# A change to a kernel

A Trainium2 kernel in Tile for eight cores. Each change is traced through the code before it is run; then its result is given, and at the end why.

## The inputs

From the reference program:

~~~python
D_MODEL = 1024
BATCH = 1
SEQ = 1024
DEPTH = 1
N_ATTN_HEADS = 8
ATTN_HEAD_DIM = 64
N_KV_GROUPS = 2
Q_LORA_RANK = 256
N_IDX_HEADS = 8
IDX_HEAD_DIM = 64
TOPK_MAX = 256
Q_BLOCK = 128
N_BUCKETS = 32
MAX_DISTANCE = 128
N_REC_HEADS = 4
REC_HEAD_DIM = 128
CHUNK = 64
FFN_HIDDEN = -(-8 * D_MODEL // (3 * 256)) * 256
ATTN_WIDTH = N_ATTN_HEADS * ATTN_HEAD_DIM
KV_WIDTH = N_KV_GROUPS * ATTN_HEAD_DIM
IDX_Q_WIDTH = N_IDX_HEADS * IDX_HEAD_DIM
REC_WIDTH = N_REC_HEADS * REC_HEAD_DIM
IN_SPLITS = [Q_LORA_RANK, KV_WIDTH, KV_WIDTH, IDX_HEAD_DIM, N_IDX_HEADS,
             REC_WIDTH, REC_WIDTH, REC_WIDTH, REC_WIDTH, 2 * D_MODEL]
IN_WIDTH = sum(IN_SPLITS)
IN_POINTS = [int(p) for p in np.cumsum(IN_SPLITS)[:-1]]
EPS = 1e-6
kernel_name = "hybrid_dsa_hgrn2_gated_block"
_drawn_inputs = setup_float32
def setup_float32(seed: int = 0) -> dict:
    key = jax.random.key(0)
    ks = jax.random.split(key, 20)
    f32 = jnp.float32
    def w(k, shape, fan_in):
        return jax.random.normal(k, shape, f32) * (fan_in ** -0.5)
    def gain(k, shape):
        return 1.0 + 0.02 * jax.random.normal(k, shape, f32)
    return {
        "x": jax.random.normal(ks[0], (BATCH, SEQ, D_MODEL), f32),
        "c": jax.random.normal(ks[1], (BATCH, D_MODEL), f32),
        "w_ada": w(ks[2], (DEPTH, D_MODEL, 6 * D_MODEL), D_MODEL),
        "b_ada": 0.02 * jax.random.normal(ks[3], (DEPTH, 6 * D_MODEL), f32),
        "norm1_w": gain(ks[4], (DEPTH, D_MODEL)),
        "w_in": w(ks[5], (DEPTH, D_MODEL, IN_WIDTH), D_MODEL),
        "q_norm_w": gain(ks[6], (DEPTH, Q_LORA_RANK)),
        "w_uq": w(ks[7], (DEPTH, Q_LORA_RANK, ATTN_WIDTH), Q_LORA_RANK),
        "w_uq_idx": w(ks[8], (DEPTH, Q_LORA_RANK, IDX_Q_WIDTH), Q_LORA_RANK),
        "rel_bias": 0.5 * jax.random.normal(ks[9], (N_BUCKETS, N_ATTN_HEADS), f32),
        "lb_logits": 0.5 * jax.random.normal(ks[10], (DEPTH + 1, REC_WIDTH), f32),
        "rec_norm_w": gain(ks[11], (DEPTH, REC_HEAD_DIM)),
        "w_branch_attn": w(ks[12], (DEPTH, ATTN_WIDTH, D_MODEL), ATTN_WIDTH),
        "w_branch_rec": w(ks[13], (DEPTH, REC_WIDTH, D_MODEL), REC_WIDTH),
        "w_out": w(ks[14], (DEPTH, D_MODEL, D_MODEL), D_MODEL),
        "norm2_w": gain(ks[15], (DEPTH, D_MODEL)),
        "w_ffn_gate": w(ks[16], (DEPTH, D_MODEL, FFN_HIDDEN), D_MODEL),
        "w_ffn_up": w(ks[17], (DEPTH, D_MODEL, FFN_HIDDEN), D_MODEL),
        "w_ffn_down": w(ks[18], (DEPTH, FFN_HIDDEN, D_MODEL), FFN_HIDDEN),
        "final_norm_w": gain(ks[19], (D_MODEL,)),
    }
def setup_float32(seed=0):
    import zlib
    import numpy as np
    out = dict(_drawn_inputs(seed))
    spreads = {}
    factors = {'norm1_w': 5.87,
     'q_norm_w': 8.0,
     'lb_logits': 5.801,
     'rec_norm_w': 8.0,
     'norm2_w': 15.811,
     'final_norm_w': 7.777,
     'rel_bias': 6.254}
    for name, (base, spread) in spreads.items():
        noise = np.random.default_rng([zlib.crc32(name.encode()), seed]).standard_normal(out[name].shape)
        drawn = base * np.exp(spread * noise) if base else spread * noise
        out[name] = __import__('jax').numpy.asarray(drawn.astype(out[name].dtype))
    for name, factor in factors.items():
        out[name] = (out[name] * factor).astype(out[name].dtype)
    return out
def setup_inputs():
    return {k: jnp.asarray(v).astype(jnp.bfloat16) for k, v in setup_float32(0).items()}
~~~

## The kernel

This version passes the check below. Parts that the changes do not touch are left out, as marked.

~~~python
import math
import numpy as np
import concourse.bass as bass
from concourse import mybir
from concourse.replica_groups import get_cc_xor_peer_info
BF = mybir.dt.bfloat16
F16 = mybir.dt.float16
F32 = mybir.dt.float32
U8 = mybir.dt.uint8
ALU = mybir.AluOpType
AF = mybir.ActivationFunctionType
AX = mybir.AxisListType
P = 128
NC = 8
D = 1024
EPS = 1e-6
NEG = -1e30
HID = 2816
NBIS = 9
BIG = 2.0 ** 100
GROUPS = [list(range(8))]
LN_SET = "natural_log_exp_and_others"
SILU_SET = "silu_and_others"
LEVELS = [64, 32, 16, 8, 4, 2, 1]
def input_shard_spec():
    return {"x": (None, ("core_a", "core_b", "hbm"), None)}
def t5_bucket_np(n):
    n = np.asarray(n, np.int64)
    nf = np.maximum(n, 1).astype(np.float32)
    large = 16 + (np.log(nf / np.float32(16)) / np.float32(math.log(8.0)) * np.float32(16)).astype(np.int32)
    large = np.minimum(large, 31)
    return np.where(n < 16, n, large)
def host_tables():
# ... lines 34 to 63 left out
    for c in range(NC):
# ... lines 65 to 73 left out
        pc[c, :, 80:88] = np.arange(1, 9)[None, :]
        pc[c, :, 88:96] = np.where(np.arange(8) < 7 - c, -1e28, 0.0)[None, :]
    t["pc"] = pc
    return t
def kernel(tc, ins, outs):
    nc = tc.nc
    V, S, G, T, SP = nc.vector, nc.scalar, nc.gpsimd, nc.tensor, nc.sync
# ... lines 81 to 87 left out
    with ExitStack() as es:
        cp = es.enter_context(tc.sbuf_pool(name="cp", bufs=1))
        wp = es.enter_context(tc.sbuf_pool(name="wp", bufs=8))
        wk = es.enter_context(tc.sbuf_pool(name="wk", bufs=2))
        pb = es.enter_context(tc.psum_pool(name="pb", bufs=4))
        pa = es.enter_context(tc.psum_pool(name="pa", bufs=2))
        ps = es.enter_context(tc.psum_pool(name="ps", bufs=1))
        dr = es.enter_context(tc.tile_pool(name="dr", bufs=1, space=bass.MemoryType.DRAM))
        bulk = []
        gate = None
        PACE = 3
        def ld(dst, src):
            i = SP.dma_start(dst, src)
            if len(bulk) >= PACE:
                tc.add_manual_dep(i.ins, bulk[-PACE].ins.name, mybir.DependencyInfo(mybir.DependencyClass.Sync, mybir.DependencyReason.DATA), reason="pace")
            if gate is not None:
                tc.add_manual_dep(i.ins, gate.ins.name, mybir.DependencyInfo(mybir.DependencyClass.Sync, mybir.DependencyReason.DATA), reason="gate")
            bulk.append(i)
        def after(i, j):
            tc.add_manual_dep(i.ins, j.ins.name, mybir.DependencyInfo(mybir.DependencyClass.NoSync, mybir.DependencyReason.DATA), reason="order")
        class Gated:
            def __init__(self, eng, ref):
                self.eng, self.ref = eng, ref
            def __getattr__(self, name):
                f = getattr(self.eng, name)
                def call(*a, **k):
                    i = f(*a, **k)
                    after(i, self.ref)
                    return i
                return call
        rows = cp.tile([P, P], BF, name="rows")
        V.memset(rows[:], 0.0)
        crow = cp.tile([8, P], BF, name="crow")
        xs = cp.tile([P, D], BF, name="xs")
        S.dma_start(xs[:], ins["x"][0, :, :])
        eye = cp.tile([P, 2, P], F16, name="eye")
# ... lines 124 to 131 left out
        def wchunk(name):
            return wp.tile([P, 4096], BF, name=name, tag="w")
        pid_sp = SP.partition_id()
        pid_v = V.partition_id()
        pidt = cp.tile([P, 8], BF, name="pidt")
# ... lines 137 to 141 left out
        identb = cp.tile([P, P], BF, name="identb")
        V.tensor_copy(identb[:], ident)
        negb = cp.tile([P, P], BF, name="negb")
        V.tensor_scalar(negb[:], ident, NEG, None, op0=ALU.mult)
        win = ins["w_in"][0, :, :].rearrange("(k p) n -> p k n", p=P)
        wqkv = wchunk("wqkv")[:].rearrange("p (k n) -> p k n", k=8)
        wkx = cp.tile([P, 8, 72], BF, name="wkx")
        ld(wqkv[:, :, 256:512], win[:, :, 256:512])
        ld(wkx[:], win[:, :, 512:584])
        wuq = cp.tile([P, 2, 512], BF, name="wuq", tag="WU")
        wui = cp.tile([P, 2, 512], BF, name="wui", tag="WI")
# ... lines 153 to 155 left out
        lbl = cp.tile([1, 2, 512], BF, name="lbl", tag="X2")
        SP.dma_start(lbl[:], ins["lb_logits"][:, :].unsqueeze(0))
        pmone = cp.tile([1, 2, P], BF, name="pmone")
        V.memset(pmone[:, 0], 1.0)
        V.memset(pmone[:, 1], -1.0)
        pc = cp.tile([P, 96], F32, name="pc")
        ld(pc[:], d_pc[bass.ds(pid_sp, 1), :, :].rearrange("a p n -> (a p) n"))
        relb = cp.tile([32, 8], BF, name="relb")
        G.dma_start(relb, ins["rel_bias"][:, :])
        oh = cp.tile([32, 384], F16, name="oh")
        G.dma_start(oh[:], d_oh[:, :])
        def halves(v, src, kk):
            h = kk // 2
            ld(v[:, 0:h], src[:, 0:h])
            ld(v[:, h:kk], src[:, h:kk])
        def wcols(name, src, c0, n):
            v = wchunk(name)[:, 0:8 * n].rearrange("p (k n) -> p k n", k=8)
            halves(v, src[:, :, c0:c0 + n], 8)
            return v
        def wrows(name, src, r0, kk):
            v = wchunk(name)[:, 0:kk * 1024].rearrange("p (k n) -> p k n", k=kk)
            halves(v, src[r0:r0 + P * kk, :].rearrange("(k p) n -> p k n", p=P), kk)
            return v
        cols = cp.tile([P, 80], F32, name="cols")
        colc = ps.tile([P, 8], BF, name="colc", tag="fil")
        T.transpose(colc[:], crow[:], identb[0:8, 0:8])
        ccol = cp.tile([P, 8], F32, name="ccol")
        V.tensor_copy(ccol[:], colc[:])
        cs = cp.tile([P, 8], F32, name="cs")
        V.tensor_scalar(cs[:], ccol[:], -44.0, None, op0=ALU.max)
        S.activation(cs[:], cs[:], AF.Exp, scale=-1.0)
        S.activation(cs[:], cs[:], AF.Ln, bias=1.0)
        S.activation(cs[:], cs[:], AF.Exp, scale=-1.0)
        V.tensor_mul(cs[:], cs[:], ccol[:])
        cact = cp.tile([P, 8, 2], F16, name="cact")
        V.tensor_copy(cact[:, :, 0], cs[:])
        V.tensor_tensor(cact[:, :, 1], cs[:], cact[:, :, 0], op=ALU.subtract)
        def gather(every, mine, stream):
            with tc.collective(replica_groups=GROUPS, shared_outs=[every[:]], sems=1, stream=stream) as cc:
                (recv,) = cc.sems
                cc.remote_dma_broadcast_einops(every[:], mine[:], remote_sem=recv, repeat="R p f -> S p R f")
                cc.wait_inc(recv, 16, acquire=[every[:]])
        rot = cp.tile([P, 16, 3, P], F16, name="rot", tag="R")
        wkd = cp.tile([P, 8, 2, 64], BF, name="wkd")
        msk = cp.tile([P, D], F32, name="msk", tag="A")
        G.iota(msk[:], [[1, D]], base=0, channel_multiplier=0, allow_small_or_imprecise_dtypes=True)
        pmA = ps.tile([P, 2, 2], F32, name="pmA", tag="sm")
# ... lines 203 to 205 left out
        mmA = cp.tile([P, 2], F32, name="mmA")
        mmA_i = V.tensor_reduce(mmA[:], pmA[:], axis=AX.X, op=ALU.add)
        modA = cp.tile([P, 8, 2], F32, name="modA")
# ... lines 209 to 213 left out
        def gather_mod(both, ref):
            mine = cp.tile([P, 4], F32, name="mineB")
            mine_i = G.tensor_tensor(mine[:], both[:, :, 0], both[:, :, 1], op=ALU.add)
            after(mine_i, ref)
            every = cp.tile([P, 8, 4], F32, name="modB")
            gather(every, mine[:], "B")
            return every, mine_i
        colp = ps.tile([P, P], BF, name="colp", tag="sm")
        T.transpose(colp[:], rows[:], identb[:])
        cols_i = V.tensor_copy(cols[:], colp[:, 0:80])
        def warm(n, pool, tag, ref):
            w = pool.tile([P, 512], F32, name="warm", tag=tag)
            for _ in range(n):
                after(T.matmul(w[:], lhsT=identb[:], rhs=xs[:, 0:512], start=True, stop=True), ref)
        warm(3, pb, "big", pmA_i)
        epst = cp.tile([P, 2], F32, name="epst")
        V.memset(epst[:, 0:1], EPS)
        V.memset(epst[:, 1:2], 0.5 * math.log(D))
        def rstd_of(ssum, n, name, width=1):
            r = cp.tile([P, width], F32, name=name)
            S.activation(r[:], ssum, AF.Ln, scale=1.0 / n, bias=epst[:, 0:1])
            S.activation(r[:], r[:], AF.Exp, scale=-0.5)
            return r
        def rstd_sum(part, last, name):
            r = cp.tile([P, 1], F32, name=name)
            S.activation(r[:], last, AF.Ln, bias=part)
            S.activation(r[:], r[:], AF.Exp, scale=-0.5, bias=epst[:, 1:2])
            return r
        junk = cp.tile([P, D], BF, name="junk")
        ss1 = cp.tile([P, 1], F32, name="ss1")
        S.activation(junk[:], xs[:], AF.Square, accum_out=ss1[:])
        r1 = rstd_of(ss1[:], D, "r1")
        dg1 = cp.tile([P, P], F16, name="dg1", tag="DG")
        after(cols_i, V.tensor_scalar(dg1[:], ident, r1[:], None, op0=ALU.mult))
        tlast = [None]
        def transT(name, src, dg):
            out = [None] * 8
            for g, (k0, k1) in enumerate(((5, 8), (0, 4), (4, 5))):
                t = (ps if g == 2 else pa).tile([P, k1 - k0, P], F32, name=f"{name}{g}", tag="fil" if g == 2 else "acc")
                for k in range(k0, k1):
                    tlast[0] = T.matmul(t[:, k - k0, :], lhsT=src[:, k * P:(k + 1) * P], rhs=dg, start=True, stop=True)
                    out[k] = t[:, k - k0, :]
            return out
        xnT = transT("xnT", xs, dg1[:])
        mA = cp.tile([P, 16], F32, name="mA")
# ... lines 259 to 261 left out
        a1 = cp.tile([P, 8], F32, name="a1")
        V.scalar_tensor_tensor(a1[:], mA[:, 8:16], 1.0, cols[:, 8:16], op0=ALU.add, op1=ALU.mult)
        KO = (5, 0, 6, 1, 7, 2, 3, 4)
        def modT(name, src, a, b):
            t0 = cp.tile([P, 5, P], F16, name=name + "a", tag="Ha")
            t1 = cp.tile([P, 3, P], F16, name=name + "b", tag="Hb")
            out = []
            for k in range(8):
                t = (t0 if k < 5 else t1)[:, k % 5, :]
                out.append(t)
            for k in KO:
                if k < 5:
                    vi = V.tensor_scalar(out[k], src[k], a[:, k:k + 1], b[:, k:k + 1], op0=ALU.mult, op1=ALU.add)
                else:
                    i = S.activation(out[k], src[k], AF.Identity, bias=b[:, k:k + 1], scale=a[:, k:k + 1])
            return out, i, vi
        hT, _, hT_i = modT("hT", xnT, a1, mA)
        def projT(out, w, c0, n, src=hT, nk=8):
            for k in KO:
                T.matmul(out, lhsT=w[:, k, c0:c0 + n], rhs=src[k], start=(k == KO[0]), stop=(k == KO[-1]))
        wuih = cp.tile([P, 2, 512], F16, name="wuih")
        wuqh = cp.tile([P, 2, 512], F16, name="wuqh")
        for w, wh in ((wui, wuih), (wuq, wuqh)):
            for k in range(2):
                i = V.tensor_scalar(wh[:, k, :], w[:, k, :], cols[:, 72 + k:73 + k], None, op0=ALU.mult)
                after(i, hT_i)
        kv_mine = cp.tile([P, 3, P], F16, name="kv_mine")
        kv_all = cp.tile([P, 8, 384], F16, name="kv_all", tag="U")
        warm(2, pb, "big", tlast[0])
        pk = pa.tile([P, 3, P], F32, name="pk", tag="acc")
# ... lines 292 to 298 left out
        ET = mybir.EngineType
        man = tc.manual_schedule(engines={ET.PE, ET.Activation, ET.DVE})
        man.__enter__()
        pq = pa.tile([P, 264], F32, name="pq", tag="acc")
# ... lines 303 to 307 left out
        lbp = ps.tile([P, 512], F32, name="lbp", tag="sm")
        for a in range(2):
            T.matmul(lbp[:], lhsT=pmone[:, a], rhs=lbl[:, a], start=(a == 0), stop=(a == 1))
        pbv = ps.tile([8, 384], F32, name="pbv", tag="fil")
        T.matmul(pbv[:], lhsT=relb, rhs=oh[:], start=True, stop=True)
        cqn = cp.tile([P, 256], F16, name="cqn")
        cqn_i = V.tensor_copy(cqn[:], pq[:, 0:256])
        ssq = cp.tile([P, 1], F32, name="ssq")
        S.activation(junk[:, 0:256], pq[:, 0:256], AF.Square, accum_out=ssq[:])
        bv = cp.tile([8, 384], F16, name="bv")
        S.copy(bv[:], pbv[:])
        wi = cp.tile([P, 8], F32, name="wi")
        V.tensor_copy(wi[:], pq[:, 256:264])
        wab = cp.tile([P, 8], F32, name="wab")
        wmx = cp.tile([P, 1], F32, name="wmx")
        sgn = cp.tile([P, 8], F32, name="sgn")
        V.tensor_scalar(sgn[:], wi[:], 0.0, 2.0, op0=ALU.is_ge, op1=ALU.mult)
        V.tensor_scalar(sgn[:], sgn[:], -1.0, None, op0=ALU.add)
        cqT_p = pa.tile([P, 2, P], F16, name="cqT_p", tag="acc")
        for k in range(2):
            T.transpose(cqT_p[:, k, :], cqn[:, k * P:(k + 1) * P], ident)
        cqT = cp.tile([P, 2, P], F16, name="cqT")
        cqT_i = V.tensor_copy(cqT[:], cqT_p[:])
        rq_ = rstd_of(ssq[:], 256, "rq_")
        c44 = cp.tile([P, 1], F32, name="c44")
        G.memset(c44[:], 44.0)
        lbb = cp.tile([P, 2, 512], F32, name="lbb", tag="LB")
        lb, lb1 = lbb[:, 0, :], lbb[:, 1, :]
        def nat(w, name, tag, pool=ps):
            p = pool.tile([P, 512], F32, name=name, tag=tag)
            for k in range(8):
                T.matmul(p[:], lhsT=hT[k], rhs=w[:, k, :], start=(k == 0), stop=(k == 7))
            return p
        def sigm1(out, src):
            S.activation(out, src, AF.Relu, bias=c44[:])
        def sigm2(out):
            S.activation(out, out, AF.Exp, scale=-1.0, bias=c44[:])
            S.activation(out, out, AF.Ln, bias=1.0)
            S.activation(out, out, AF.Exp, scale=-1.0)
        def sigm_ops(out, src):
            return [lambda: sigm1(out, src),
                    lambda: S.activation(out, out, AF.Exp, scale=-1.0, bias=c44[:]),
                    lambda: S.activation(out, out, AF.Ln, bias=1.0),
                    lambda: S.activation(out, out, AF.Exp, scale=-1.0)]
        lbs = sigm_ops(lb, lbp[:])
        lbs[0]()
        lbs[1]()
        V.tensor_mul(wab[:], wi[:], sgn[:])
        dsg = cp.tile([P, 8, P], F16, name="dsg")
        def dsg_op(h):
            return (G if h % 2 else V).tensor_scalar(dsg[:, h, :], ident, sgn[:, h:h + 1], None, op0=ALU.mult)
        dsg_op(0)
        V.tensor_reduce(wmx[:], wab[:], axis=AX.X, op=ALU.max)
        dsg_op(2)
        V.tensor_scalar(wmx[:], wmx[:], 8.0, 1e-30, op0=ALU.mult, op1=ALU.max)
        dsg_op(4)
        V.reciprocal(wmx[:], wmx[:])
        dsg_op(6)
        rq8 = cp.tile([P, 1], F32, name="rq8")
        V.tensor_scalar(rq8[:], rq_[:], 0.125, None, op0=ALU.mult)
        V.tensor_scalar(wab[:], wab[:], wmx[:], rq_[:], op0=ALU.mult, op1=ALU.mult)
        for h in (1, 3, 5, 7):
            dsg_i = dsg_op(h)
        warm(1, pb, "big", hT_i)
        pqi = pa.tile([P, 8, 64], F32, name="pqi", tag="acc")
        for k in range(2):
            T.matmul(pqi[:].rearrange("p a b -> p (a b)"), lhsT=cqT[:, k, :], rhs=wuih[:, k, :], start=(k == 0), stop=(k == 1))
        pqn = pb.tile([P, 512], F32, name="pqn", tag="big")
        for k in range(2):
            T.matmul(pqn[:], lhsT=cqT[:, k, :], rhs=wuqh[:, k, :], start=(k == 0), stop=(k == 1))
        prf = ps.tile([P, 512], F32, name="prf", tag="fil")
        for k in range(3):
            T.matmul(prf[:], lhsT=hT[k], rhs=wrf[:, k, :], start=(k == 0), stop=False)
        qis = cp.tile([P, 8, 64], F16, name="qis")
        V.tensor_tensor(qis[:], pqi[:], wab[:].unsqueeze(2).to_broadcast([P, 8, 64]), op=ALU.mult)
        qn = cp.tile([P, 4, 2, 64], F16, name="qn", tag="WH")
        S.activation(qn[:].rearrange("p b g d -> p g b d"), pqn[:].rearrange("p (g b d) -> p g b d", g=2, b=4), AF.Copy, scale=rq8[:])
        lbs[2]()
        lbs[3]()
        qiT_p = pa.tile([P, 4, P], F16, name="qiT_p", tag="acc")
# ... lines 388 to 390 left out
        qT_p = ps.tile([P, 4, P], F16, name="qT_p", tag="sm")
        for b in range(4):
            T.transpose(qT_p[:, b, :], qn[:, b].rearrange("p g d -> p (g d)"), ident)
        qT = cp.tile([P, 2, 4, P], F16, name="qT")
        after(G.memset(qT[64:128, 0], 0.0), dsg_i)
        after(G.memset(qT[0:64, 1], 0.0), dsg_i)
        qiT = cp.tile([P, 4, P], F16, name="qiT")
# ... lines 398 to 400 left out
        bvd = dr.tile([8, 384], F16, name="bvd")
        after(G.dma_start(bvd[:], bv[:]), dsg_i)
        nb = cp.tile([P, 8, 256], F16, name="nb")
        src = bvd[:]
        G.dma_start(nb[:], bass.AP(tensor=src.tensor, offset=src.offset, ap=[[1, P], [384, 8], [1, 256]]))
        kva = kv_all[:].rearrange("p r (a b) -> p r a b", a=3)
        rot_i = V.tensor_copy(rot[:, bass.ds(7 - pid_v, 8), 2, :], kva[:, :, 2, :])
        V.tensor_copy(rot[:, bass.ds(7 - pid_v, 8), 0:2, :], kva[:, :, 0:2, :])
        gate = cqn_i
        cmat = cp.tile([P, 9, P], F16, name="cmat")
# ... lines 411 to 413 left out
        mlev = cp.tile([P, 8, 32], U8, name="mlev")
# ... lines 415 to 422 left out
        fg = cp.tile([P, 512], F32, name="fg", tag="F2")
        Pm = cp.tile([P, 4, P], F16, name="Pm")
        Pc = cp.tile([P, 4, 32], F16, name="Pc")
        after(G.memset(Pm[:], 0.0), dsg_i)
        after(G.memset(Pc[:], 0.0), dsg_i)
        mk0 = Gated(G, dsg_i)
        mk0.tensor_scalar(msk[:], msk[:], -1e-7, None, op0=ALU.mult)
        mk3 = msk[:].rearrange("p (s k) -> p s k", s=8)
        mk0.tensor_tensor(mk3, mk3, pc[:, 88:96].unsqueeze(2).to_broadcast([P, 8, P]), op=ALU.add)
        mk0.affine_select(msk[:, 896:1024], msk[:, 896:1024], [[-1, P]], ALU.is_ge, -1e28, base=0, channel_multiplier=1)
        cnt = cp.tile([P, NBIS], F32, name="cnt")
        thr = cp.tile([P, 1], F32, name="thr")
        cmx = cp.tile([P, 1], F32, name="cmx")
        tj = cp.tile([P, 2], F32, name="tj")
        G.memset(cmx[:], 0.0)
        stp = cp.tile([P, NBIS + 1], F32, name="stp")
        G.tensor_copy(thr[:], pc[:, 0:1])
        for it in range(NBIS + 1):
            G.tensor_scalar(stp[:, it:it + 1], pc[:, 1:2], 0.5 ** (it + 1), None, op0=ALU.mult)
        sco = [pa.tile([P, 512], F32, name=f"sco{n}", tag="acc") for n in range(2)]
        def idx_mm(i):
            b, n = i // 2, i % 2
            lg = [pb.tile([P, 512], F32, name=f"lg{i}{u}", tag="big") for u in range(2)]
            for u in range(2):
                T.matmul(lg[u][:], lhsT=qiT[64 * u:64 * u + 64, b, :], rhs=rot[64 * u:64 * u + 64, 4 * n:4 * n + 4, 2, :], start=True, stop=True)
            return lg
        def qT_copy(u):
            S.copy(qT[64 * u:64 * u + 64, u], qT_p[64 * u:64 * u + 64])
# ... lines 451 to 453 left out
        for i in range(8):
            b, n = i // 2, i % 2
            r0 = wk.tile([P, 512], F16, name="r0", tag="r0")
            r1_ = wk.tile([P, 512], F16, name="r1_", tag="r1")
            S.activation(r0[:], lgs[i][0][:], AF.Relu)
            V.tensor_scalar(r1_[:], lgs[i][1][:], 0.0, None, op0=ALU.max)
            if i in fgs:
                fgs[i]()
            if i + 2 < 8:
                lgs.append(idx_mm(i + 2))
            for u, r in enumerate((r0, r1_)):
                sco_i = T.matmul(sco[n][:], lhsT=dsg[:, 2 * b + u, :], rhs=r[:], start=(i < 2 and u == 0), stop=(i >= 6 and u == 1))
        st = cp.tile([P, 16], F32, name="st")
        c18 = cp.tile([P, 1], F32, name="c18")
        G.memset(c18[:], 1e-18)
        junk2 = cp.tile([P, D], BF, name="junk2")
        s32 = cp.tile([P, D], F32, name="s32", tag="B")
        h0, h1 = slice(0, 512), slice(512, 1024)
        S.activation(junk[:, h0], sco[0][:], AF.Identity, accum_out=st[:, 13:14])
        V.tensor_scalar(junk[:, h1], sco[1][:], 1.0, 0.0, op0=ALU.mult, op1=ALU.add, accum_out=st[:, 14:15])
        S.activation(junk2[:, h0], sco[0][:], AF.Square, scale=1.0 / 32.0, accum_out=st[:, 0:1])
        S.activation(junk2[:, h1], sco[1][:], AF.Square, scale=1.0 / 32.0, accum_out=st[:, 1:2])
        V.tensor_tensor(s32[:, h0], sco[0][:], msk[:, h0], op=ALU.add)
        mean = st[:, 2:3]
# ... lines 478 to 483 left out
        S.activation(st[:, 4:5], st[:, 3:4], AF.Ln, bias=c18[:])
        S.activation(st[:, 6:7], st[:, 4:5], AF.Exp, scale=-0.5)
        st_i = S.activation(st[:, 5:6], st[:, 4:5], AF.Exp, scale=0.5)
        s16 = cp.tile([P, D], BF, name="s16")
        V.tensor_scalar(s16[:], s32[:], mean, st[:, 6:7], op0=ALU.subtract, op1=ALU.mult)
        def first(i, e):
            after(i, sco_i if e is T else st_i)
            return i
        G.tensor_scalar(lb1, lb, -1.0, 1.0, op0=ALU.mult, op1=ALU.add)
        G.tensor_mul(fg[:], fg[:], lb1)
        G.tensor_add(fg[:], fg[:], lb)
        kk = cp.tile([P, 512], F16, name="kk")
        G.tensor_scalar(kk[:], fg[:], -1.0, 1.0, op0=ALU.mult, op1=ALU.add)
        g16 = cp.tile([P, 512], F16, name="g16")
        pri = nat(wri, "pri", "fil")
        vv = cp.tile([P, 512], F16, name="vv")
        S.copy(vv[:], pri[:])
        prq = ps.tile([P, 4, P], F32, name="prq", tag="sm")
# ... lines 502 to 504 left out
        sq = cp.tile([P, 512], F32, name="sq", tag="F1")
        rqc = cp.tile([P, 512], F32, name="rqc", tag="F3")
# ... lines 507 to 512 left out
        kT_p = ps.tile([P, 4, P], F16, name="kT_p", tag="fil")
        for h in range(4):
            T.transpose(kT_p[:, h, :], kk[:, h * P:(h + 1) * P], ident)
        kkT = cp.tile([P, 4, P], F16, name="kkT")
        S.copy(kkT[:], kT_p[:])
        eT = cp.tile([P, 4, 8, P], F16, name="eT", tag="E")
        qk = cp.tile([P, 7, 4, P], F16, name="qk", tag="Q")
        cm8 = cmat[:, 0:8, :].rearrange("p a b -> p (a b)")
        pes = {}
        def decay_mm(h):
            for n in range(2):
                pe_ = (pb if h == 3 else pa).tile([P, 512], F32, name=f"pe{h}{n}", tag="big" if h == 3 else "acc")
                T.matmul(pe_[:], lhsT=g16[:, h * P:(h + 1) * P], rhs=cm8[:, 512 * n:512 * n + 512], start=True, stop=True)
                pes[h, n] = pe_
        def decay_exp(h):
            for n in range(2):
                S.activation(eT[:, h, 4 * n:4 * n + 4].rearrange("p a b -> p (a b)"), pes[h, n][:], AF.Exp)
        pgs = {}
        def gate_mm(i, half, pool=pb, tag="big"):
            if half == 0:
                pgs[i] = pool.tile([P, 512], F32, name=f"pg{i}", tag=tag)
            for b in (2 * half, 2 * half + 1):
                projT(pgs[i][:, b * P:(b + 1) * P], wgt[i], b * P, P)
        sg = cp.tile([P, 512], F16, name="sg", tag="F3b")
        gat = cp.tile([P, 16, P], F16, name="gat")
        gatf = gat[:].rearrange("p a b -> p (a b)")
        def gate_copy(i):
            S.copy(gatf[:, 512 * i:512 * i + 512], pgs[i][:])
        u_mine = cp.tile([P, 520], F16, name="u_mine")
        u_all = cp.tile([P, 8, 520], F16, name="u_all", tag="U")
        qqT = cp.tile([P, 4, P], F16, name="qqT")
        decay_mm(0)
        pend = ps.tile([P, 512], F32, name="pend", tag="fil")
        T.matmul(pend[:], lhsT=cmat[:, 8, :], rhs=g16[:], start=True, stop=True)
        decay_exp(0)
        kend = cp.tile([P, 512], F16, name="kend", tag="KR")
# ... lines 549 to 551 left out
        ptot = ps.tile([P, 4], F32, name="ptot", tag="fil")
# ... lines 553 to 556 left out
        ld4 = cp.tile([P, 4], F32, name="ld4")
# ... lines 558 to 562 left out
        pu = ps.tile([P, 4, P], F32, name="pu", tag="fil")
# ... lines 564 to 580 left out
        gate_copy(2)
        jk_i = G.tensor_scalar(junk2[:], s16[:], -1e3, -BIG, op0=ALU.max, op1=ALU.mult)
        for l, n in enumerate(LEVELS):
            ev = eT[:, :, l, :].rearrange("p h (b two n) -> p h b two n", two=2, n=n)
            ov = qk[:, l].rearrange("p h (b two n) -> p h b two n", two=2, n=n)
# ... lines 586 to 589 left out
        qA = cp.tile([P, 4, P], F16, name="qA")
        def top(it, part):
            if part == 0:
                V.scalar_tensor_tensor(tj[:, 1:2], cnt[:, it:it + 1], 256.0, cnt[:, it:it + 1], op0=ALU.is_lt, op1=ALU.mult)
            else:
                V.tensor_tensor(cmx[:], cmx[:], tj[:, 1:2], op=ALU.max)
        for it in range(NBIS):
            V.tensor_scalar(junk[:], s16[:], thr[:], 0.0, op0=ALU.is_ge, op1=ALU.add, accum_out=cnt[:, it:it + 1])
# ... lines 598 to 609 left out
        yv = cp.tile([P, D], F32, name="yv", tag="C")
# ... lines 611 to 614 left out
        m8 = cp.tile([P, 8], F32, name="m8")
        V.max(m8[:], yv[:])
        V.tensor_scalar(st[:, 11:12], rr, 8.5, lo, op0=ALU.is_ge, op1=ALU.mult)
        j8 = cp.tile([P, 8], F32, name="j8")
        V.scalar_tensor_tensor(j8[:], pc[:, 80:88], rr, m8[:], op0=ALU.is_equal, op1=ALU.mult, accum_out=st[:, 10:11])
        V.tensor_scalar(st[:, 12:13], st[:, 10:11], st[:, 11:12], -1e27, op0=ALU.add, op1=ALU.max)
        sel = cp.tile([P, D], BF, name="sel")
        V.tensor_scalar(sel[:], s32[:], st[:, 12:13], NEG, op0=ALU.is_lt, op1=ALU.mult)
        oat = pa.tile([P, 8, 64], F32, name="oat", tag="acc")
        lsum = cp.tile([P, 8], F32, name="lsum")
        nmax = cp.tile([P, 8], F32, name="nmax")
        nm0 = cp.tile([P, 8], F32, name="nm0")
        scs, mss, prs, pTs, pTps = [], [], [], [], []
        def hd(i):
            return i // 2 + 4 * (i % 2)
        def att_mm(i):
            b, u = i // 2, i % 2
            sc = [pb.tile([P, 512], F32, name=f"sc{i}{n}", tag="big") for n in range(2)]
            for n in range(2):
                T.matmul(sc[n][:], lhsT=qT[:, u, b, :], rhs=rot[:, 4 * n:4 * n + 4, 0, :], start=True, stop=(n == 0))
            T.matmul(sc[1][:, 256:512], lhsT=anti, rhs=nb[:, hd(i), :], start=False, stop=True)
            scs.append(sc)
        def att_ms(i, between=None):
            h = hd(i)
            ms = cp.tile([P, D], F32, name="ms", tag="C" if i % 2 == 0 else "B")
            for n in range(2):
                hs = slice(512 * n, 512 * n + 512)
                V.tensor_tensor_reduce(ms[:, hs], scs[i][n][:], sel[:, hs], scale=-1.0, scalar=nm0[:, h:h + 1] if n else 3e38, op0=ALU.add, op1=ALU.min, accum_out=(nmax if n else nm0)[:, h:h + 1])
                if n == 0 and between is not None:
                    between()
            mss.append(ms)
        def att_exp(i):
            h = hd(i)
            pr = wk.tile([P, D], F16, name="pr", tag="pr")
            S.activation(pr[:], mss[i][:], AF.Exp, bias=nmax[:, h:h + 1], scale=-1.0, accum_out=lsum[:, h:h + 1])
            prs.append(pr)
        def att_tr(i):
            pT_p = (ps if i % 2 else pa).tile([P, 8, P], F16, name="pT_p", tag="sm" if i % 2 else "acc")
            for j in range(8):
                T.transpose(pT_p[:, j, :], prs[i][:, j * P:(j + 1) * P], ident)
            pTps.append(pT_p)
            pTs.append(wk.tile([P, 8, P], F16, name="pT", tag="pT"))
        def att_pv(i):
            for j in range(8):
                T.matmul(oat[:, hd(i), :], lhsT=pTs[i][:, j, :], rhs=rot[:, j, 1, 64 * (i % 2):64 * (i % 2) + 64], start=(j == 0), stop=(j == 7))
        ONV = (1, 5, 6)
        wj = cp.tile([P, 4, 7], F32, name="wj")
        def state_weights():
            ldm = cp.tile([P, 8, 4], F32, name="ldm")
            G.tensor_tensor(ldm[:], u_all[:, :, 512:516], u_all[:, :, 516:520], op=ALU.add)
            G.tensor_tensor(ldm[:], ldm[:], pc[:, 8:16].unsqueeze(2).to_broadcast([P, 8, 4]), op=ALU.mult)
            for j in range(6, 0, -1):
                G.tensor_tensor(ldm[:, j], ldm[:, j], ldm[:, j + 1], op=ALU.add)
            wj_i = G.tensor_tensor(wj[:, :, 0:7], ldm[:, 1:8].rearrange("p j h -> p h j"), pc[:, 72:79].unsqueeze(1).to_broadcast([P, 4, 7]), op=ALU.add)
            return wj_i
        def state_scale(ref):
            S.activation(wj[:].rearrange("p a b -> p (a b)"), wj[:].rearrange("p a b -> p (a b)"), AF.Exp)
            for j in range(7):
                uj = u_all[:, j, 0:512].rearrange("p (h d) -> p h d", h=4)
                us_i = G.tensor_tensor(uj, uj, wj[:, :, j:j + 1].to_broadcast([P, 4, P]), op=ALU.mult)
                if j == 1:
                    after(us_i, ref)
            return us_i
        lev = []
        def wide_mm(h0):
            if not lev:
                lev.append(ps.tile([P, 4, P], F32, name="pA", tag="fil"))
            for h in (h0, h0 + 1):
                for l, s0, n in ((0, 0, 64), (1, 0, 32), (1, 64, 32)):
                    T.matmul(lev[0][s0:s0 + n, h, s0 + n:s0 + 2 * n], lhsT=qk[:, l, h, s0:s0 + n], rhs=qk[:, l, h, s0 + n:s0 + 2 * n], start=True, stop=True)
        def wide_copy(k):
            s0, n = ((0, 64), (0, 32), (64, 32))[k]
            V.tensor_copy(Pm[s0:s0 + n, :, s0 + n:s0 + 2 * n], lev[0][s0:s0 + n, :, s0 + n:s0 + 2 * n])
        def near_mm(l0, l1):
            pC = ps.tile([P, 4, 4, 32], F32, name="pC", tag="fil")
            for l in range(l0, l1):
                for h in range(4):
                    for j in range(4):
                        js = slice(32 * j, 32 * j + 32)
                        a, b = (qk[:, l, h, js], qk[:, l, h, js]) if l < 7 else (kkT[:, h, js], qqT[:, h, js])
                        T.matmul(pC[js, l - l0, h, :], lhsT=a, rhs=b, start=True, stop=True, tile_position=(0, 32 * j))
            lev.append(pC)
        def near_copy(l0, l1):
            for l in range(l0, l1):
                V.copy_predicated(Pc[:], mlev[:, l, :].unsqueeze(1).to_broadcast([P, 4, 32]), lev[-1][:, l - l0])
        def near_place():
            for j in range(4):
                js = slice(32 * j, 32 * j + 32)
                V.tensor_copy(Pm[js, :, js], Pc[js])
        pm_t = []
        mmB = cp.tile([P, 4, 2], F32, name="mmB")
        mB = cp.tile([P, 32], F32, name="mB")
        a2 = cp.tile([P, 8], F32, name="a2")
        mg = cp.tile([P, 2, 8], F16, name="mg")
        po_t = []
        def pmB_mm():
            pm = ps.tile([P, 4, 2], F32, name="pmB", tag="fil")
            pm_t.append(pm)
            for b in range(4):
                for k in range(8):
                    T.matmul(pm[:, b, :], lhsT=wadaBv[:, k, b * P:(b + 1) * P], rhs=cact[:, k, :], start=(k == 0), stop=(k == 7))
        def modB_chain():
            after(G.tensor_tensor(mB[:], modB[:].rearrange("p a b -> p (a b)"), cols[:, 40:72], op=ALU.add), us_i)
            G.tensor_scalar(mg[:, 0, :], mB[:, 0:8], 0.5, None, op0=ALU.mult)
            G.tensor_copy(mg[:, 1, :], mB[:, 24:32])
            G.tensor_scalar(a2[:], mB[:, 16:24], 1.0, None, op0=ALU.add)
            G.tensor_tensor(a2[:], a2[:], cols[:, 16:24], op=ALU.mult)
        gbp = []
        def gb_mm(q):
            g = pb.tile([P, 512], F32, name=f"gbp{q}", tag="big")
            for k in range(4):
                r = 4 * q + k
                T.matmul(g[:, k * P:(k + 1) * P], lhsT=ident[0:16, r:r + 1].to_broadcast([16, P]), rhs=mgT[:], start=True, stop=True)
            gbp.append(g)
        sso = cp.tile([P, 4], F32, name="sso")
        def sso_op(h):
            S.activation(junk[:, 0:128], po_t[0][:, h, :], AF.Square, accum_out=sso[:, h:h + 1])
        def po_mm(h):
            if not po_t:
                po_t.append(ps.tile([P, 4, P], F32, name="po", tag="fil"))
            po = po_t[0]
            for j in range(7):
                T.matmul(po[:, h, :], lhsT=qA[:, h, :], rhs=u_all[:, j, h * P:(h + 1) * P], start=(j == 0), stop=False)
            T.matmul(po[:, h, :], lhsT=Pm[:, h, :], rhs=vv[:, h * P:(h + 1) * P], start=False, stop=True)
# ... lines 739 to 742 left out
        for i in range(10):
            cv = i - 2 if i - 2 in ONV else None
            def vcopy(c=cv, i=i):
                if c is not None:
                    V.tensor_copy(pTs[c][:], pTps[c][:])
                if i == 2:
                    for k in range(3):
                        wide_copy(k)
                if i == 4:
                    near_copy(2, 6)
                if i == 5:
                    near_copy(6, 8)
                if i == 6:
                    near_place()
            if i + 1 < 8:
                att_mm(i + 1)
            if i < 8:
                att_ms(i, vcopy)
            else:
                vcopy()
            if 1 <= i < 9:
                att_exp(i - 1)
            if 2 <= i < 9 and cv is None:
                S.copy(pTs[i - 2][:], pTps[i - 2][:])
            if 3 <= i < 9:
# ... lines 768 to 796 left out
        mgT_p = pb.tile([16, P], F16, name="mgT_p", tag="big")
        T.transpose(mgT_p[:], mg[:].rearrange("p a b -> p (a b)"), ident)
        mgT = cp.tile([16, P], F16, name="mgT")
        V.tensor_copy(mgT[:], mgT_p[:])
        gbt = cp.tile([P, 2, D], F16, name="gbt")
        gb = [gbt[:, 0, :], gbt[:, 1, :]]
        def gb_copy(q):
            S.copy(gb[q // 2][:, 512 * (q % 2):512 * (q % 2) + 512], gbp[q][:])
        linv = cp.tile([P, 8], F32, name="linv")
        V.reciprocal(linv[:], lsum[:])
        att_pv(7)
        def fill(n, tag="sm"):
            w = ps.tile([P, 512], F32, name="warm", tag=tag)
            for _ in range(n):
                w_i = T.matmul(w[:], lhsT=identb[:], rhs=xs[:, 0:512], start=True, stop=True)
            return w_i
# ... lines 813 to 815 left out
        on = cp.tile([P, 8, 64], F16, name="on", tag="ON")
        V.tensor_tensor(on[:], oat[:], linv[:].unsqueeze(2).to_broadcast([P, 8, 64]), op=ALU.mult)
        ro = rstd_of(sso[:], 128, "ro", 4)
        S.preload_act_table_set(SILU_SET)
        S.activation(sg[:], sg[:], AF.Silu)
        S.activation(gatf[:, 0:1024], gatf[:, 0:1024], AF.Tanh, scale=0.5)
        gb_copy(0)
        gb_copy(1)
        S.activation(gatf[:, 1024:2048], gatf[:, 1024:2048], AF.Tanh, scale=0.5)
        S.preload_act_table_set(LN_SET)
        oT_p = pa.tile([P, 4, P], F16, name="oT_p", tag="acc")
# ... lines 827 to 830 left out
        recn = cp.tile([P, 4, P], F16, name="recn", tag="F2")
        V.tensor_tensor(recn[:], po_t[0][:], ro[:].unsqueeze(2).to_broadcast([P, 4, P]), op=ALU.mult)
        oT = cp.tile([P, 4, P], F16, name="oT")
        V.tensor_copy(oT[:], oT_p[:])
        rec = cp.tile([P, 512], F16, name="rec", tag="KR")
# ... lines 836 to 839 left out
        SPARE = {4: "Q", 5: "U", 6: "R"}
        for i in range(11):
            c = cp.tile([P, 4096], BF, name=f"wgu{i}", tag=SPARE[i]) if i in SPARE else wchunk(f"wgu{i}")
# ... lines 843 to 846 left out
        fnw = cp.tile([P, D], BF, name="fnw", tag="X")
        fnr = cp.tile([1, 2, 512], BF, name="fnr", tag="WI")
        SP.dma_start(fnr[:].rearrange("p a b -> p (a b)"), ins["final_norm_w"][:].unsqueeze(0))
        wd_s = ins["w_ffn_down"][0, :, :].rearrange("(k p) n -> p k n", p=P)
        wdA, wdR = {}, {}
        def wd_main(q):
            wdA[q] = wchunk(f"wdA{q}")[:].rearrange("p (k n) -> p k n", k=16)
            halves(wdA[q][:, 0:8], wd_s[:, 0:8, 256 * q:256 * q + 256], 8)
            halves(wdA[q][:, 8:16], wd_s[:, 8:16, 256 * q:256 * q + 256], 8)
        def wd_rest(m):
            v = wchunk(f"wdR{m}")[:, 0:3072].rearrange("p (a k n) -> p a k n", a=2, k=6)
            for a in range(2):
                q = 2 * m + a
                ld(v[:, a], wd_s[:, 16:22, 256 * q:256 * q + 256])
                wdR[q] = v[:, a]
# ... lines 862 to 867 left out
        def branch_mm(w, src, n, name):
            py = pb.tile([P, 512], F32, name=f"py{name}{n}", tag="big")
            for b in range(4):
                for k in range(4):
                    T.matmul(py[:, b * P:(b + 1) * P], lhsT=w[:, k, (4 * n + b) * P:(4 * n + b + 1) * P], rhs=src[:, k, :], start=(k == 0), stop=(k == 3))
            return py
        def branch_gate(py, first, n, name):
            o = cp.tile([P, 512], F16, name=f"{name}{n}", tag=f"{name}{n}")
            c0 = 128 * first + 512 * n
            V.scalar_tensor_tensor(o[:], gatf[:, c0:c0 + 512], 1.0, py[:], op0=ALU.add, op1=ALU.mult)
            return o
        pa0 = branch_mm(wba_v, oT, 0, "ma")
        rT_p = ps.tile([P, 4, P], F16, name="rT_p", tag="fil")
        for k in range(4):
            T.transpose(rT_p[:, k, :], rec[:, k * P:(k + 1) * P], ident)
        recT = cp.tile([P, 4, P], F16, name="recT", tag="ON")
        V.tensor_scalar(recT[:], rT_p[:], cols[:, 74:75], None, op0=ALU.mult)
        pa1 = branch_mm(wba_v, oT, 1, "ma")
        matt = [branch_gate(pa0, 0, 0, "ma"), branch_gate(pa1, 0, 1, "ma")]
# ... lines 887 to 891 left out
        mixT = []
        for n, py in enumerate((pr0, pr1)):
            mrec.append(branch_gate(py, 8, n, "mr"))
            V.tensor_tensor(matt[n][:], matt[n][:], mrec[n][:], op=ALU.add)
            mixT += [matt[n][:, k * P:(k + 1) * P] for k in range(4)]
        pw = [pa.tile([P, 512], F32, name=f"pw{n}", tag="acc") for n in range(2)]
        pw2 = ps.tile([P, 256], F32, name="pw2", tag="sm")
        WS = [(pw[0][:], 0, 512), (pw[1][:, 0:256], 512, 768), (pw2[:], 768, 1024)]
# ... lines 900 to 907 left out
        ss2 = cp.tile([P, 3], F32, name="ss2")
        x2h = cp.tile([P, D], F16, name="x2h", tag="X2")
        for n, (out, c0, c1) in enumerate(WS):
            hs = slice(c0, c1)
            V.tensor_tensor(x2h[:, hs], out, gb[0][:, hs], op=ALU.mult)
            V.tensor_tensor(x2h[:, hs], x2h[:, hs], xs[:, hs], op=ALU.add)
            S.activation(junk[:, hs], x2h[:, hs], AF.Square, accum_out=ss2[:, n:n + 1])
        V.tensor_scalar(ss2[:, 0:1], ss2[:, 0:1], ss2[:, 1:2], D * EPS, op0=ALU.add, op1=ALU.add)
        r2 = rstd_sum(ss2[:, 0:1], ss2[:, 2:3], "r2")
        dg2 = cp.tile([P, P], F16, name="dg2", tag="DG")
        V.tensor_scalar(dg2[:], ident, r2[:], None, op0=ALU.mult)
        x2T = transT("x2T", x2h, dg2[:])
        h2T, last, _ = modT("h2T", x2T, a2, mB[:, 8:16])
        after(S.preload_act_table_set(SILU_SET), last)
        man.__exit__(None, None, None)
        hid = cp.tile([P, 22, P], BF, name="hid", tag="E")
        for i in range(11):
            if i == 6:
                for a, tag in enumerate(("fil", "sm")):
                    fnp = ps.tile([P, 512], F32, name="fnp", tag=tag)
                    after(T.matmul(fnp[:], lhsT=pmone[:, 0], rhs=fnr[:, a], start=True, stop=True), last)
                    after(S.copy(fnw[:, 512 * a:512 * a + 512], fnp[:]), last)
            ph = [pb.tile([P, 512], F32, name=f"ph{a}", tag="big") for a in range(2)]
            for a in range(2):
                for b in range(2):
                    projT(ph[a][:, b * P:(b + 1) * P], wgu[i][:, a], b * P, P, src=h2T)
            sgt = wk.tile([P, 2, P], F32, name="sgt", tag="r0")
            last = S.activation(sgt[:], ph[0][:, 0:256].rearrange("p (a b) -> p a b", a=2), AF.Silu)
            V.tensor_tensor(hid[:, 2 * i:2 * i + 2, :], sgt[:], ph[1][:, 0:256].rearrange("p (a b) -> p a b", a=2), op=ALU.mult)
        man2 = tc.manual_schedule(engines={ET.PE, ET.Activation, ET.DVE})
        man2.__enter__()
        after(S.preload_act_table_set(LN_SET), last)
        x3 = cp.tile([P, D], F32, name="x3", tag="B")
        xf = cp.tile([P, D], F32, name="xf", tag="C")
        ss3 = cp.tile([P, 4], F32, name="ss3")
        y0 = cp.tile([P, 512], BF, name="y0", tag="WU")
        y1 = cp.tile([P, 512], BF, name="y1", tag="KR")
        ys = (y0, y1)
        for q in range(4):
            hs = slice(256 * q, 256 * q + 256)
            pf = (pa if q < 2 else pb).tile([P, 256], F32, name=f"pf{q}", tag="acc" if q < 2 else "big")
            KD = list(range(22)) if q < 3 else list(range(16, 22)) + list(range(16))
            for k in KD:
                T.matmul(pf[:], lhsT=hid[:, k, :], rhs=wdR[q][:, k - 16, :] if k >= 16 else wdA[q][:, k, :], start=(k == KD[0]), stop=(k == KD[-1]))
            V.tensor_tensor(x3[:, hs], pf[:], gb[1][:, hs], op=ALU.mult)
            V.tensor_tensor(x3[:, hs], x3[:, hs], x2h[:, hs], op=ALU.add)
            S.activation(junk[:, hs], x3[:, hs], AF.Square, accum_out=ss3[:, q:q + 1])
            if q == 3:
                V.tensor_tensor(xf[:, hs], x3[:, hs], fnw[:, hs], op=ALU.mult)
            else:
                G.tensor_tensor(xf[:, hs], x3[:, hs], fnw[:, hs], op=ALU.mult)
            if q == 2:
                V.tensor_scalar(ss3[:, 0:1], ss3[:, 0:1], ss3[:, 1:2], D * EPS, op0=ALU.add, op1=ALU.add)
                V.tensor_tensor(ss3[:, 0:1], ss3[:, 0:1], ss3[:, 2:3], op=ALU.add)
        r3 = rstd_sum(ss3[:, 0:1], ss3[:, 3:4], "r3")
        V.tensor_scalar(y0[:, 0:384], xf[:, 0:384], r3[:], None, op0=ALU.mult)
        S.activation(y0[:, 384:512], xf[:, 384:512], AF.Copy, scale=r3[:])
        S.activation(y1[:, 0:256], xf[:, 512:768], AF.Copy, scale=r3[:])
        V.tensor_scalar(y1[:, 256:512], xf[:, 768:1024], r3[:], None, op0=ALU.mult)
        man2.__exit__(None, None, None)
        ya = [wp.tile([P, 8, 512], BF, name=f"y_all{n}", tag="w") for n in range(2)]
        o = outs[0][0, :, :].rearrange("(r p) d -> p r d", r=8)
        HS = [slice(512 * n, 512 * n + 512) for n in range(2)]
        for n in range(2):
            SP.dma_start(o[:, 0, HS[n]], ys[n][:])
        with tc.collective(replica_groups=GROUPS, shared_outs=[ya[0][:], ya[1][:]], sems=4, stream="y") as cc:
            for arm in tc.SwitchCoreId([mybir.EngineType.Pool], n=128):
                rank = arm.logical % 8
                def route(r):
                    return get_cc_xor_peer_info(arm.logical - rank + r, r, node_id_4=arm.node_id_4)
                lanes = [bin(route(r).peer_dma_mask).count("1") for r in range(1, 8)]
                near = [r for r in range(1, 8) if lanes[r - 1] == max(lanes)]
                if rank == 0:
                    cc.wait_entry_barrier(synchronizes=[ya[0][:], ya[1][:]])
                    for far in range(2):
                        ranks = [r for r in range(1, 8) if (r not in near) == bool(far)]
                        if not ranks:
                            continue
                        for n in range(2):
                            cc.wait_inc(cc.sems[2 * far + n], sum(lanes[r - 1] for r in ranks), acquire=[ya[n][:, r, :] for r in ranks])
                            for r0 in ranks:
                                if r0 - 1 in ranks:
                                    continue
                                r1 = r0
                                while r1 + 1 in ranks:
                                    r1 += 1
                                G.dma_start(o[:, r0:r1 + 1, HS[n]], ya[n][:, r0:r1 + 1, :])
                else:
                    to, far = route(rank), int(rank not in near)
                    for n in range(2):
                        cc.remote_dma(ya[n][:, rank, :], ys[n][:], remote_sem=cc.sems[2 * far + n], pid=to.peer_pid, routing_id=to.peer_routing_id, dma_engine_mask=to.peer_dma_mask)
~~~

## The check

Each version is built for the chip and then run in the instruction-level simulator with its race detector on. The run must end, and the outputs must be finite and agree with the reference within bounds. A version can fail by a data race, a semaphore race, a deadlock, NaN or inf, wrong values, a read of memory that it has not written, or a refusal by the build. The simulator fills memory that was never written with NaN and refuses most reads of bytes that still belong to an earlier tile. Tile gives a tile its slot at its first write; tiles of one tag take their slots in the order in which the code first writes them, while other ready work may be reordered; a deadlock over slots is found when the kernel is built.

## Change 1, to the kernel above

~~~diff
--- before.py
+++ after.py
@@ -727,6 +727,8 @@
                 T.matmul(g[:, k * P:(k + 1) * P], lhsT=ident[0:16, r:r + 1].to_broadcast([16, P]), rhs=mgT[:], start=True, stop=True)
             gbp.append(g)
         sso = cp.tile([P, 4], F32, name="sso")
+        r3a = cp.tile([P, 8], F32, name="r3a")
+        G.memset(r3a[:], 1.0)
         def sso_op(h):
             S.activation(junk[:, 0:128], po_t[0][:, h, :], AF.Square, accum_out=sso[:, h:h + 1])
         def po_mm(h):
@@ -938,7 +940,10 @@
         man2.__enter__()
         after(S.preload_act_table_set(LN_SET), last)
         x3 = cp.tile([P, D], F32, name="x3", tag="B")
-        xf = cp.tile([P, D], F32, name="xf", tag="C")
+        zA = cp.tile([P, 512], BF, name="zA", tag="F2")
+        zB = cp.tile([P, 256], BF, name="zB", tag="F3b")
+        zC = cp.tile([P, 256], BF, name="zC", tag="ON")
+        zs = (zA[:, 0:256], zA[:, 256:512], zB[:], zC[:])
         ss3 = cp.tile([P, 4], F32, name="ss3")
         y0 = cp.tile([P, 512], BF, name="y0", tag="WU")
         y1 = cp.tile([P, 512], BF, name="y1", tag="KR")
@@ -952,47 +957,40 @@
             V.tensor_tensor(x3[:, hs], pf[:], gb[1][:, hs], op=ALU.mult)
             V.tensor_tensor(x3[:, hs], x3[:, hs], x2h[:, hs], op=ALU.add)
             S.activation(junk[:, hs], x3[:, hs], AF.Square, accum_out=ss3[:, q:q + 1])
-            if q == 3:
-                V.tensor_tensor(xf[:, hs], x3[:, hs], fnw[:, hs], op=ALU.mult)
-            else:
-                G.tensor_tensor(xf[:, hs], x3[:, hs], fnw[:, hs], op=ALU.mult)
+            V.tensor_tensor(zs[q], x3[:, hs], fnw[:, hs], op=ALU.mult)
             if q == 2:
                 V.tensor_scalar(ss3[:, 0:1], ss3[:, 0:1], ss3[:, 1:2], D * EPS, op0=ALU.add, op1=ALU.add)
                 V.tensor_tensor(ss3[:, 0:1], ss3[:, 0:1], ss3[:, 2:3], op=ALU.add)
         r3 = rstd_sum(ss3[:, 0:1], ss3[:, 3:4], "r3")
-        V.tensor_scalar(y0[:, 0:384], xf[:, 0:384], r3[:], None, op0=ALU.mult)
-        S.activation(y0[:, 384:512], xf[:, 384:512], AF.Copy, scale=r3[:])
-        S.activation(y1[:, 0:256], xf[:, 512:768], AF.Copy, scale=r3[:])
-        V.tensor_scalar(y1[:, 256:512], xf[:, 768:1024], r3[:], None, op0=ALU.mult)
+        V.tensor_scalar(y0[:], zA[:], r3[:], None, op0=ALU.mult)
+        V.tensor_scalar(y1[:, 0:256], zB[:], r3[:], None, op0=ALU.mult)
+        V.tensor_scalar(y1[:, 256:512], zC[:], r3[:], None, op0=ALU.mult)
         man2.__exit__(None, None, None)
         ya = [wp.tile([P, 8, 512], BF, name=f"y_all{n}", tag="w") for n in range(2)]
         o = outs[0][0, :, :].rearrange("(r p) d -> p r d", r=8)
         HS = [slice(512 * n, 512 * n + 512) for n in range(2)]
         for n in range(2):
             SP.dma_start(o[:, 0, HS[n]], ys[n][:])
-        with tc.collective(replica_groups=GROUPS, shared_outs=[ya[0][:], ya[1][:]], sems=4, stream="y") as cc:
+        PARTS = [(zA[:], ya[0][:]), (zB[:], ya[1][:, :, 0:256]), (zC[:], ya[1][:, :, 256:512]), (r3[:], r3a[:].unsqueeze(2))]
+        with tc.collective(replica_groups=GROUPS, shared_outs=[ya[0][:], ya[1][:], r3a[:]], sems=4, stream="y") as cc:
             for arm in tc.SwitchCoreId([mybir.EngineType.Pool], n=128):
                 rank = arm.logical % 8
                 def route(r):
                     return get_cc_xor_peer_info(arm.logical - rank + r, r, node_id_4=arm.node_id_4)
-                lanes = [bin(route(r).peer_dma_mask).count("1") for r in range(1, 8)]
-                near = [r for r in range(1, 8) if lanes[r - 1] == max(lanes)]
                 if rank == 0:
-                    cc.wait_entry_barrier(synchronizes=[ya[0][:], ya[1][:]])
-                    for far in range(2):
-                        ranks = [r for r in range(1, 8) if (r not in near) == bool(far)]
-                        if not ranks:
-                            continue
-                        for n in range(2):
-                            cc.wait_inc(cc.sems[2 * far + n], sum(lanes[r - 1] for r in ranks), acquire=[ya[n][:, r, :] for r in ranks])
-                            for r0 in ranks:
-                                if r0 - 1 in ranks:
-                                    continue
-                                r1 = r0
-                                while r1 + 1 in ranks:
-                                    r1 += 1
-                                G.dma_start(o[:, r0:r1 + 1, HS[n]], ya[n][:, r0:r1 + 1, :])
+                    cc.wait_entry_barrier(synchronizes=[ya[0][:], ya[1][:], r3a[:]])
+                    lanes = sum(bin(route(r).peer_dma_mask).count("1") for r in range(1, 8))
+                    for n, (src, dst) in enumerate(PARTS):
+                        cc.wait_inc(cc.sems[n], lanes, acquire=[dst])
                 else:
-                    to, far = route(rank), int(rank not in near)
-                    for n in range(2):
-                        cc.remote_dma(ya[n][:, rank, :], ys[n][:], remote_sem=cc.sems[2 * far + n], pid=to.peer_pid, routing_id=to.peer_routing_id, dma_engine_mask=to.peer_dma_mask)
+                    to = route(rank)
+                    for n, (src, dst) in enumerate(PARTS):
+                        cc.remote_dma(dst[:, rank, :], src, remote_sem=cc.sems[n], pid=to.peer_pid, routing_id=to.peer_routing_id, dma_engine_mask=to.peer_dma_mask)
+        for r in range(1, 8):
+            for n in range(2):
+                v = ya[n][:, r, :]
+                if r in (3, 6):
+                    S.activation(v, v, AF.Copy, scale=r3a[:, r:r + 1])
+                else:
+                    V.tensor_scalar(v, v, r3a[:, r:r + 1], None, op0=ALU.mult)
+                SP.dma_start(o[:, r, HS[n]], v)
~~~

### Trace

1. Hunks in order.
 - A: a new tile `r3a` [P, 8] F32 in `cp`, set to 1.0 on Pool, beside `sso`.
 - B: `xf` (tag "C") goes. `zA` (BF, 512, tag "F2"), `zB` (BF, 256, tag "F3b"), `zC` (BF, 256, tag "ON") and the list `zs` come.
 - C: the product with `fnw` is now always on VectorE, into `zs[q]`.
 - D: `y0`, `y1` are built on VectorE from the z tiles and `r3`.
 - E: `PARTS` has four source and destination pairs; `r3a` joins `shared_outs`; the near and far split goes.
 - F: the rank 0 arm waits on four semaphores and issues no output DMA; the other arms send four pieces.
 - G: after the collective, a loop with r from 1 to 7 scales `ya[n][:, r, :]` in place on VectorE or ScalarE and stores it from SP.

2. Hunk B, tags. "F2" holds `fg` at 512 × 4 = 2048 bytes, then `recn` at 1024; `zA` needs 1024. "F3b" holds `sg` at 1024; `zB` needs 512. "ON" holds `on` and `recT` at 1024 each; `zC` needs 512. No tag grows.
 Are the older tiles finished? `recT` feeds the branch products and `sg` and `recn` feed `rec`, partly in left-out lines. All stand before the FFN in the code, and Tile orders a slot's new first write after the old tile's release. Without `xf`, tag "C" keeps its size from `yv` and `ms`. Growth is `r3a` only, 32 bytes before padding.

3. Hunk C, first, middle and last trips. q = 0 writes `zA[:, 0:256]`, q = 1 `zA[:, 256:512]`, q = 2 all of `zB`, q = 3 all of `zC`. Each reads 256 columns of F32 `x3` and BF `fnw`, both in SBUF and starting at partition 0, so the two-input quadrant hazard in the Trainium skill's VectorE page does not arise. Both inputs are written before: `x3` just above, `fnw` at i == 6 of the FFN loop.

4. Hunk D. `y0` reads `zA`, written at q = 0 and 1; the halves of `y1` read `zB` and `zC`. All 1024 columns of y are covered. The scale `r3` is [P, 1] F32, a legal pointer scalar. Rounding z to BF and then y to BF costs two small roundings, with no precision-sensitive sum between them.

5. Hunk E, shapes. `ya[0][:]` is [P, 8, 512], so `dst[:, rank, :]` is [P, 512] against `zA`. `ya[1][:, :, 0:256]` gives [P, 256] against `zB`, and 256:512 against `zC`. `r3a[:].unsqueeze(2)` is [P, 8, 1], so its row is [P, 1] against `r3`, F32 to F32. Dtypes match in all four.

6. Hunk F, semaphores. Is a count wrong? `cc.sems[n]` now receives one piece from each of ranks 1 to 7, each adding the popcount of its mask, and rank 0 waits for the sum over r = 1..7. With four parts and `sems=4`, no semaphore is shared between parts, so no increment of another part can meet a wait. The removed near and far waits went with the sends that raised `2 * far + n`. The counts close.
 Could a remote write land before the memset of `r3a`? `shared_outs=[ya[0][:], ya[1][:], r3a[:]]` names it, and its writer stands far earlier in the code.

7. Hunk G on core 0. For r = 1, n = 0, `v` is `ya[0][:, 1, :]`, filled by the remote write and acquired by the wait with n = 0; `r3a[:, 1:2]` is acquired with n = 3. For r = 3 and 6 ScalarE performs `AF.Copy` with a pointer scale; the others run on VectorE. For r = 7, n = 1, `ya[1][:, 7, :]` needs the waits n = 1 and n = 2, both acquiring halves of that row. The SP store follows the in-place write of the same region. Rows 1 to 7 are stored, and row 0 comes from `ys`. The values on core 0 are right.

8. Hunk G on cores 1 to 7. Which core executes the loop? It stands outside `for arm in tc.SwitchCoreId(...)`, and only the Pool engine is switched. Hence VectorE, ScalarE and SP run it on every core. Who writes `ya` on core 3, for example? The senders are the arms with rank not 0. `route(r)` is built with `arm.logical - rank + r` and the xor distance `r`, so for `r = rank` the xor takes core `rank` to the core of rank 0 in its group: every send goes to rank 0. No core sends to core 3. The arm for rank 3 issues four `cc.remote_dma` calls outward and no wait. No other line writes `ya`: it is declared by `wp.tile(... tag="w")` just before.

9. What lies in those bytes on core 3? Tag "w" has `bufs=8` slots of 4096 × 2 = 8192 bytes, and 8 × 512 × 2 = 8192 for each `ya`. The slots held `wqkv`, `wgu`, `wdA` and `wdR` chunks before. So `V.tensor_scalar(v, v, r3a[:, r:r + 1], None, op0=ALU.mult)` at r = 1, n = 0 reads bytes last written as an earlier weight tile, or bytes never written.
 The memset of `r3a` to 1.0 gives those cores a defined scale, but gives `ya` nothing. Does the declaration `shared_outs=[ya[0][:], ya[1][:], r3a[:]]` close it? It orders the accesses and counts as a write for scheduling; it moves no bytes on core 3. The check refuses most reads of bytes that still belong to an earlier tile, whether or not the result matters to the final output. Before the change, every read of `ya` was inside the `rank == 0` arm and after its wait, so this read is new.

10. Remaining: is the z data stable while sent? After the sends nothing writes `zA`, `zB`, `zC` or `r3`; the y computation only reads them. The loop's in-place writes touch `ya` only, and on core 0 they follow the acquires. No PSUM is touched by the new code, and DMA sources and destinations are SBUF or DRAM. No wait forms a cycle, since rank 0 needs only the senders, which need only the entry barrier.

11. Weighing: the arithmetic, shapes, tags and counts hold on core 0. The ungated loop reads `ya` on seven cores where nothing has filled it, on every schedule. The one doubt is whether the simulator treats the declared shared output as transferred ownership on cores that receive nothing; leftover finite weights would then be harmless there. The forecast is a refused read of stale or unwritten bytes in the scaling loop on a core other than rank 0.

Verdict before the run: it reads memory that it has not written, or goes out of bounds (chance of passing: 24 in 100).

### Result

The version read memory that it had not written, or went out of bounds.

~~~text
concourse.bass_interp.WorkerFailure: Worker process crashed during simulation: 2 (exit code 1), 3 (exit code 1), 6 (exit code 1), 8 (exit code 1)
Worker 2 raised RuntimeError: Attempt to read data for sbuf tensor y_all0_2218 (id: 222) accessed memory that's potentially conflicting with
- wgu9_1469 (line 133, id: 181)
(The other workers' errors are in this exception's `raised`, and on stderr.)
~~~

## Trying a fix

Steps 8 and 9 found this fault. In worker 2, `y_all0_2218` (id 222) is `ya[0]`, and `wgu9_1469` (id 181) is the FFN chunk `wgu9`, an earlier tenant of tag "w". The repair confines scaling and stores to rank 0's Pool arm, after its waits.

~~~diff
--- before.py
+++ after.py
@@ -983,14 +983,11 @@
                     for n, (src, dst) in enumerate(PARTS):
                         cc.wait_inc(cc.sems[n], lanes, acquire=[dst])
+                    for n in range(2):
+                        for r in range(1, 8):
+                            v = ya[n][:, r, :]
+                            G.tensor_scalar(v, v, r3a[:, r:r + 1], None, op0=ALU.mult)
+                        G.dma_start(o[:, 1:8, HS[n]], ya[n][:, 1:8, :])
                 else:
                     to = route(rank)
                     for n, (src, dst) in enumerate(PARTS):
                         cc.remote_dma(dst[:, rank, :], src, remote_sem=cc.sems[n], pid=to.peer_pid, routing_id=to.peer_routing_id, dma_engine_mask=to.peer_dma_mask)
-        for r in range(1, 8):
-            for n in range(2):
-                v = ya[n][:, r, :]
-                if r in (3, 6):
-                    S.activation(v, v, AF.Copy, scale=r3a[:, r:r + 1])
-                else:
-                    V.tensor_scalar(v, v, r3a[:, r:r + 1], None, op0=ALU.mult)
-                SP.dma_start(o[:, r, HS[n]], v)
~~~

Only rank 0 now reads `ya`, and its reads follow the acquires on all four semaphores. The senders read only their z tiles and `r3`. Pool is the engine the switch covers, and both operands are in SBUF. Rows 1 to 7 are stored in two DMAs, row 0 as before. The remaining risk is a fault hidden by the crash, such as the acquire of `r3a` through `unsqueeze(2)`, the 4-byte remote piece, or rounding. Chance of passing: 80 in 100.

The patched version passed the check.

The run confirms that the scaling and the stores pass inside rank 0's Pool arm; the patched version was not run on a chip. The patch cures the fault: seven cores no longer touch `ya`, and receiver-side scaling stays. It gives up the split of that scaling over VectorE and ScalarE, and the per-row stores from SP. No read now needs the 1.0 in `r3a`; its memset was not tested apart.

## Why change 1 failed

The rule that decides the case is the check's own: most reads of bytes that still belong to an earlier tile are refused, whether or not the result is used. `shared_outs=` moves no bytes on a core that receives none. In the kernel before the change every read of `ya` stood in the `rank == 0` arm and was ordered behind its acquires.

On a chip the old weights would be scaled by 1.0 and stored on cores whose `ya` rows are no result in the passing kernel either, so only the checker objects (not run).

The trace in hindsight. The forecast was right, and steps 8 and 9 decided it. Step 6 is false where it says "rank 0 waits for the sum", and so is line F of step 1 where the rank 0 arm "waits on four semaphores": `cc.wait_inc` executes nothing by default and holds no engine; this core's later accesses to the buffers in `acquire=` wait for the count. Its counts do close. The result settles step 11's doubt: declaring a shared output does not transfer the old bytes on cores that receive nothing. Step 2 rested partly on left-out lines for the last readers of the reused tags. No second fault was named, and the patched version showed none.

To carry over. When work on a received buffer moves out of a per-core arm, check that every core which now runs it has that buffer written; a declared shared output fills nothing on cores that only send.
